# A change to a kernel

A Trainium2 kernel in raw Bass. Each change is traced through the code before it is run; then its result is given, and at the end why.

## The inputs

From the reference program:

~~~python
D_MODEL = 2048
BATCH = 1
SEQ = 256
DEPTH = 2
MIX_WIDTH = D_MODEL
HEAD_DIM = 128
ATTN_WIDTH = MIX_WIDTH // 2
N_HEADS = ATTN_WIDTH // HEAD_DIM
POOL_WIDTH = MIX_WIDTH - ATTN_WIDTH
POOL_WINDOWS = (2, 4, 8, 16)
N_POOL_GROUPS = len(POOL_WINDOWS)
POOL_GROUP = POOL_WIDTH // N_POOL_GROUPS
IN_WIDTH = 3 * ATTN_WIDTH + POOL_WIDTH
DILATED_CONFIGS = ((128, 1), (512, 4), (2048, 16))
Q_BLOCK = 64
ROPE_DIM = HEAD_DIM // 4
ROPE_THETA = 500000.0
D_FF = 4 * D_MODEL
EPS = 1e-6
NEG_BIG = -1e30
kernel_name = "hybrid_dilated_attn_multiscale_pool_encoder"
_drawn_inputs = setup_inputs
def setup_inputs(seed: int = 0) -> dict:
    key = jax.random.key(seed)
    ks = jax.random.split(key, 16)
    f32 = jnp.float32
    def gain(k, n):
        return 1.0 + 0.05 * jax.random.normal(k, (DEPTH, n), f32)
    x = jax.random.normal(ks[0], (BATCH, SEQ, D_MODEL), f32)
    positions = jnp.broadcast_to(jnp.arange(SEQ, dtype=jnp.int32), (BATCH, SEQ))
    return {
        "x": x,
        "positions": positions,
        "g_mix_pre": gain(ks[1], D_MODEL),
        "w_in": jax.random.normal(ks[2], (DEPTH, D_MODEL, IN_WIDTH), f32) * D_MODEL ** -0.5,
        "g_attn_out": gain(ks[3], ATTN_WIDTH),
        "w_pool": jax.random.normal(ks[4], (DEPTH, N_POOL_GROUPS, POOL_GROUP, POOL_GROUP), f32) * POOL_GROUP ** -0.5,
        "pool_scale": 1.0 + 0.1 * jax.random.normal(ks[5], (DEPTH, POOL_WIDTH), f32),
        "g_pool_out": gain(ks[6], POOL_WIDTH),
        "w_out": jax.random.normal(ks[7], (DEPTH, MIX_WIDTH, D_MODEL), f32) * MIX_WIDTH ** -0.5,
        "g_mix_post": gain(ks[8], D_MODEL),
        "g_ffn_pre": gain(ks[9], D_MODEL),
        "w_up": jax.random.normal(ks[10], (DEPTH, D_MODEL, D_FF), f32) * D_MODEL ** -0.5,
        "w_down": jax.random.normal(ks[11], (DEPTH, D_FF, D_MODEL), f32) * D_FF ** -0.5,
        "g_ffn_post": gain(ks[12], D_MODEL),
    }
def setup_inputs(seed=0):
    import zlib
    import numpy as np
    out = dict(_drawn_inputs(seed))
    spreads = {}
    factors = {}
    for name, (base, spread) in spreads.items():
        noise = np.random.default_rng([zlib.crc32(name.encode()), seed]).standard_normal(out[name].shape)
        drawn = base * np.exp(spread * noise) if base else spread * noise
        out[name] = __import__('jax').numpy.asarray(drawn.astype(out[name].dtype))
    for name, factor in factors.items():
        out[name] = (out[name] * factor).astype(out[name].dtype)
    return out
~~~

## The kernel

This version passes the check below. Parts that the changes do not touch are left out, as marked.

~~~python
import numpy as np
import concourse.bass as bass
from concourse import mybir
F32 = mybir.dt.float32
F32R = mybir.dt.float32r
I32 = mybir.dt.int32
ALU = mybir.AluOpType
ACT = mybir.ActivationFunctionType
AX = mybir.AxisListType
P = 128
D = 2048
SEQ = 256
DEPTH = 2
T = SEQ // P
HALF_W = D // 2
HEADS = HALF_W // 128
WINDOWS = (2, 4, 8, 16)
GROUP = HALF_W // len(WINDOWS)
D_FF = 4 * D
ROPE = 32
# ... lines 21 to 23 left out
CH = 512
KT = D // P
PAIRS = 4
FF_GROUPS = D_FF // D
UNITS_A = 8
CHUNKS = D // CH
# ... lines 30 to 45 left out
SQ_H2 = 12
SQ_F = 20
SQ_LAYER = 28
# ... lines 49 to 61 left out
EDGE = max(WINDOWS) // 2
RING = 2 * PAIRS
# ... lines 64 to 69 left out
SEVEN_AT = (0, PAIRS, RING, RING + PAIRS)
# ... lines 71 to 73 left out
def seven_no(l, g, j, n):
    return ((l * WIDE_LAYER) + g * 2 + j) * len(SEVEN_AT) + n
# ... lines 76 to 82 left out
def build(nc, x_in, positions, g_mix_pre, w_in, g_attn_out, w_pool, pool_scale, g_pool_out,
          w_out, g_mix_post, g_ffn_pre, w_up, w_down, g_ffn_post, out):
    top = [((nc.sbuf_base + 31) // 32) * 32]
    def region(nbytes):
        at = top[0]
        top[0] += (nbytes + 31) // 32 * 32
        assert top[0] <= nc.sbuf_usable_end, top[0]
        return at
    def at(name, shape, dtype, offset):
        return nc.alloc_sbuf_tensor_at(name, shape, dtype, offset=offset)
    def own(name, shape, dtype=F32):
        return at(name, shape, dtype, region(4 * int(np.prod(shape[1:]))))
    r_x = region(4 * T * D)
    x = at("x", [P, T, D], F32, r_x)
    kept_sums = at("kept_sums", [P, T, SHARED, CH], F32, r_x)
    x_kept = nc.dram_tensor("x_kept", (DEPTH, T, P, D), F32, kind="Internal").ap()
    raw = own("raw", [P, RAW, 2 * CH])
    w_hi = own("w_hi", [P, RING, 2 * CH], F32R)
    w_lo = own("w_lo", [P, RING, 2 * CH], F32R)
    r_h = region(2 * 4 * KT * SEQ)
# ... lines 103 to 110 left out
    r_f = region(2 * 4 * KT * SEQ)
    f_hi = at("f_hi", [P, KT, SEQ], F32R, r_f)
    f_lo = at("f_lo", [P, KT, SEQ], F32R, r_f + 4 * KT * SEQ)
    wp_hi = at("wp_hi", [P, len(WINDOWS) * 2, GROUP], F32R, r_f)
    wp_lo = at("wp_lo", [P, len(WINDOWS) * 2, GROUP], F32R, r_f + 4 * (KT + 8) * SEQ)
# ... lines 116 to 122 left out
    r_acc = region(4 * T * D)
    acc = at("acc", [P, T, D], F32, r_acc)
    pooled_all = at("pooled_all", [P, 2 * len(WINDOWS), SEQ], F32, r_acc)
    pooled_hi = at("pooled_hi", [P, 2 * len(WINDOWS), SEQ], F32R, r_acc)
    tmp_i = at("tmp_i", [P, T, SEQ], I32, r_acc + 4 * D)
    tmp = [at(f"tmp{n}", [P, T, SEQ], F32, r_acc + 4 * D + 2048 * (n + 1)) for n in range(3)]
    r_qkv = region(4 * 6 * T * CH)
    assert r_qkv == r_acc + 4 * T * D
    proj = at("proj", [P, UNITS_A, T, CH], F32, r_acc + 4 * D)
    r_pooled = r_acc + 4 * D + 4 * 6 * T * CH
    pooled = at("pooled", [P, 2 * len(WINDOWS), SEQ], F32, r_pooled)
    pooled_lo = at("pooled_lo", [P, 2 * len(WINDOWS), SEQ], F32R, r_pooled)
    junk = at("junk", [P, CH], F32, r_qkv + 4 * T * CH)
    h_f = at("h_f", [P, T, 4, P], F32, r_qkv + 8 * T * CH)
    act_f = at("act_f", [P, T, CH], F32, r_qkv)
    r_post = region(4 * D)
    post_row = at("post_row", [P, D], F32, r_post)
    w_pool_s = at("w_pool_s", [P, len(WINDOWS) * 2, GROUP], F32, r_post)
    r_xg = region(4 * XG_SLOTS * CH)
# ... lines 142 to 158 stand in the diff
    gains_half = own("gains_half", [P, 3, DEPTH + 1, KT // 2])
    gain = own("gain", [P, G_LAYER])
    cos_t = own("cos_t", [P, T, ROPE // 2])
    sin_t = own("sin_t", [P, T, ROPE // 2])
    pos_i = own("pos_i", [P, T], I32)
    ss_x = own("ss_x", [P, T, CHUNKS])
    ss_post = own("ss_post", [P, T, CHUNKS])
    mean_sq = own("mean_sq", [P, 12])
    rstd = own("rstd", [P, 12])
    neg_max = own("neg_max", [P, HEADS, T])
    den = own("den", [P, HEADS, T])
    rden = own("rden", [P, HEADS, T])
    minus_half = own("minus_half", [P, 2])
    minus_one = own("minus_one", [P, 1])
    ones = own("ones", [P, 1])
    warm = own("warm", [P, 1])
    rt = [own(f"rt{n}", [P, T, ROPE // 2]) for n in range(6)]
    rt_i = own("rt_i", [P, T, ROPE // 2], I32)
    pos_f = own("pos_f", [P, T])
    freq = own("freq", [P, ROPE // 2])
# ... lines 179 to 181 left out
    t_bank = [nc.alloc_psum_tensor(f"t_bank{n}", [P, CH], F32) for n in range(2)]
    o_bank = nc.alloc_psum_tensor("o_bank", [P, CH], F32)
    ssa_bank = nc.alloc_psum_tensor("ssa_bank", [P, CH], F32)
    sem = nc.alloc_semaphore
# ... lines 186 to 203 left out
    sq_done, mean_ready, rstd_ready = sem("sq_done"), sem("mean_ready"), sem("rstd_ready")
    x_squared = sem("x_squared")
    post_ready, last_ready = sem("post_ready"), sem("last_ready")
    third_done = sem("third_done")
    s_step, s_hi_made, s_lo_made = sem("s_step"), sem("s_hi_made"), sem("s_lo_made")
# ... lines 209 to 214 stand in the diff
                                                         sem("gains_ready"), sem("gain_ready"))
    ident_made, table_step, count_ready, bias_ready = (sem("ident_made"), sem("table_step"),
                                                      sem("count_ready"), sem("bias_ready"))
# ... lines 218 to 252 left out
    with nc.Block() as block:
        @block.sync
        def _(sp):
# ... lines 256 to 284 left out
            def load_group(l, g, last=False):
# ... lines 286 to 292 left out
                low = g * D + HALF_W
# ... lines 294 to 348 left out
            for t in range(T):
                for c in range(CHUNKS):
                    sp.wait_ge(x_ready, 16 * DEPTH + t * CHUNKS + c + 1)
# ... lines 352 to 354 left out
        def _(pe):
            def pair(t, p, hu, half, hi, lo, k0, bank, first, last, result):
                slot = half * PAIRS + p
                begin, end = first and p == 0, last and p == PAIRS - 1
# ... lines 359 to 374 left out
            def unit(hu, result, hi, lo, before=None, tokens_first=False):
                for n in range(4):
                    t, half = (n // 2, n % 2) if tokens_first else (n % 2, n // 2)
# ... lines 378 to 382 left out
            def turned_unit(hu, result, before=None):
                for n in range(4):
                    b, half = n % 2, n // 2
                    if half == 0:
                        pe.wait_ge(acc_free[b], result + 1)
                    for p in range(PAIRS):
# ... lines 389 to 391 left out
                        if b == 0:
                            pe.wait_ge(lo_made, (hu + half) * PAIRS + p + 1 + RAW)
# ... lines 394 to 457 left out
            def first_pair(t, s):
                half, p = s // PAIRS, s % PAIRS
# ... lines 460 to 486 left out
            for l in range(DEPTH):
# ... lines 488 to 564 left out
                def mix_values(c):
# ... lines 566 to 571 left out
                    for e in range(2):
                        h = 2 * c + e
                        pe.wait_ge(tb_free[e], l * 8 + 2 * c + 2)
                        for kt in range(T):
                            mm = pe.matmul(o_bank[:, e * SEQ:(e + 1) * SEQ],
# ... lines 577 to 633 left out
                def turn_f(t):
                    pe.wait_ge(f_ready, l * 32 + t + 1)
                    for j in range(4):
                        tr = pe.transpose(t_bank[t][:, h_cols(j)], act_f[:, t, h_cols(j)],
                                          ident[:, :])
                    tr.then_inc(tb_done[t], 1)
                def three(bank, xh, xl, wh, wl, start, stop):
                    pe.matmul(bank, xh, in_turn(wh), start=start, stop=False)
                    pe.matmul(bank, xh, in_turn(wl), start=False, stop=False)
                    return pe.matmul(bank, xl, in_turn(wh), start=False, stop=stop)
                def bank_free(t, c, j, result):
                    pe.wait_ge(acc_free[t], result + (c if j else 1))
                def seven(g, j, n, hu, result):
                    i = SEVEN_AT[n]
                    no, s0, s1 = seven_no(l, g, j, n), i % RING, i % RING + 1
                    k0, k1 = K_ORDER[i], K_ORDER[i + 1]
                    first, end = n == 0, n == len(SEVEN_AT) - 1
# ... lines 651 to 656 stand in the diff
                    if first and not (isinstance(g, int) and l + g + j == 0):
                        pe.wait_ge(shared_free, shared_done(l, g, j))
                    pe.wait_ge(lo_made, (hu + i // PAIRS) * PAIRS + 2 + RAW)
                    three(ssa_bank[:, :], sh[:, 2, :], sl[:, 2, :], w_hi[:, s0, right],
# ... lines 661 to 667 stand in the diff
                    if first:
# ... lines 669 to 683 stand in the diff
                        if i in SEVEN_AT:
                            seven(g, j, SEVEN_AT.index(i), hu, result)
                        if i - i % 2 in SEVEN_AT:
                            continue
                        pe.wait_ge(lo_made, (hu + i // PAIRS) * PAIRS + i % PAIRS + 1 + RAW)
                        if j == 0:
                            pe.wait_ge(flo_made, l * 32 + g * 8 + kt // 2 + 1)
                        for t in range(T):
                            for c in range(2):
# ... lines 693 to 695 left out
                                mm = three(acc_pair[t][:, c, :], f_hi[:, kt, h_cols(t)],
# ... lines 697 to 700 left out
                                elif i == SLOTS - 1 and t == 0:
                                    mm.then_inc(acc_done, 1)
                                elif i == SLOTS - 1:
                                    mm.then_inc(third_done, 1)
                def group(g, first, last):
                    hu = hu0 + HU_F + g * HU_GROUP
                    r = a0 + ACC_F + g * (2 * CHUNKS)
                    if first:
# ... lines 709 to 718 left out
                    with pe.Fori(2 if first else 0, CHUNKS) as u:
                        turned_unit(hu + u * 2, r + u)
                    def down_last(n, p):
                        if (n, p) in ((2, 3), (3, 2), (3, 3)) and l < DEPTH - 1:
# ... lines 723 to 735 left out
        def _(act):
            def split_hi(hu, half, which=range(PAIRS)):
                for p in which:
                    act.wait_ge(raw_loaded[p], hu * 16 + 16)
                    act.wait_ge(w_used, hu * PAIRS + p + 1)
                    act.copy(w_hi[:, half * PAIRS + p, :], raw[:, p, :]).then_inc(hi_made, 1)
            def side_hi(n, hu, which=range(PAIRS)):
                for p in which:
# ... lines 744 to 746 left out
                    act.copy(w_hi[:, PAIRS + p, :], raw_side[:, p, :]).then_inc(hi_made, 1)
            def h_hi_pair(bank, g, dst):
                for n in range(2):
                    for j in (2 * n, 2 * n + 1):
                        hi = act.mul(dst[:, j, :], bank[:, h_cols(j)],
                                     gain[:, g + j:g + j + 1])
                    hi.then_inc(h_hi_made, 1)
            def stationary_hi(i, dst, slot, k):
                act.wait_ge(xg_ready, i + 1)
                act.copy(dst, xg[:, slot, :].rearrange("p (k n) -> p k n", k=k)).then_inc(st_hi, 1)
            def h_chunks(l, h, which):
                for i in which:
                    t, c = i // CHUNKS, i % CHUNKS
                    act.wait_ge(tb_done[i % 2], l * TB_LAYER + (0, TB_H2)[h] + i // 2 + 1)
                    h_hi_pair(t_bank[i % 2], (G_MIX, G_FFN)[h] + 4 * c,
                              h_hi[:, 4 * c:4 * c + 4, h_cols(t)])
            def h_squares(l, h, t, which=range(CHUNKS)):
                for c in which:
# ... lines 765 to 769 left out
                    if h or i:
                        act.wait_ge(sq_done, l * SQ_LAYER + (0, SQ_H2)[h] + i)
                    act.activation(junk[:, :], x[:, t, c_cols(c)], ACT.Square,
                                   accum_out=ss_x[:, t, c:c + 1]).then_inc(sq_done, 1)
# ... lines 774 to 799 left out
            def h_first(t):
                act.wait_ge(h_f_ready, t + 1)
                act.copy(h_hi[:, 0:4, h_cols(t)], h_f[:, t, :, :]).then_inc(h_hi_made, 2)
# ... lines 803 to 808 left out
            act.copy(warm[:, :], ones[:, :]).then_inc(warm_done, 1)
# ... lines 810 to 833 left out
            for l in range(DEPTH):
# ... lines 835 to 849 left out
                act.copy(rstd_row[:, :], o_bank[:, 0:SEQ]).then_inc(row_ready, 1)
# ... lines 851 to 874 left out
                def y_parts(g):
# ... lines 876 to 884 left out
                    for m in range(2):
                        col = G_POOL + 2 * g + m
                        hi = act.mul(f_hi[:, 8 + 2 * g + m, :],
                                     s_bank[g % 2][:, m * SEQ:(m + 1) * SEQ], gain[:, col:col + 1])
                    hi.then_inc(y_hi_made, 1)
# ... lines 890 to 897 left out
                def take_qk(c):
                    for e in range(2):
                        act.wait_ge(tb_done[e], l * TB_LAYER + TB_QK + 2 * c + 1)
                        act.copy(qk_hi[:, e, :], t_bank[e][:, :]).then_inc(qk_hi_made, 1)
                def exponentials(c):
                    for e in range(2):
                        h = 2 * c + e
                        act.wait_ge(max_ready, l * HEADS + h + 1)
                        for t in range(T):
                            ex = act.activation(probs[:, e, t, :], probs[:, e, t, :], ACT.Exp,
                                                bias=neg_max[:, h, t:t + 1],
# ... lines 909 to 916 left out
                def take_probs_t(c):
                    for e in range(2):
                        act.wait_ge(tb_done[e], l * TB_LAYER + TB_QK + 2 * c + 2)
                        act.copy(probs_t[:, e, :, :],
                                 t_bank[e][:, :].rearrange("p (k n) -> p k n", k=2)
# ... lines 922 to 927 left out
                for c in range(CHUNKS):
# ... lines 929 to 933 left out
                    act.activation(o_sq[:, :], o_bank[:, :], ACT.Square).then_inc(o_squared, 1)
# ... lines 935 to 946 left out
                def post_square(base, n, result, t, c):
                    act.wait_ge(acc_free[t], 1 + result + 1)
                    act.wait_ge(sq_done, l * SQ_LAYER + base + n)
                    act.activation(junk[:, :], acc[:, t, ld(c * CH, CH)], ACT.Square,
                                   accum_out=ss_post[:, t, ld(c, 1)]).then_inc(sq_done, 1)
# ... lines 952 to 970 left out
                def f_chunk_hi(t):
                    act.wait_ge(tb_done[t], l * TB_LAYER + TB_F + 1)
                    act.copy(f_out(f_hi, 0, t), t_bank[t][:, :].rearrange("p (k n) -> p k n", k=4)
                             ).then_inc(fhi_made, 1)
                def turned_hi(g, u, b):
                    act.wait_ge(f_ready, l * 32 + g * 8 + u * 2 + b + 1)
                    act.copy(f_part(f_hi, u, b),
                             act_f[:, b, :].rearrange("p (k n) -> p k n", k=2)
                             ).then_inc(fhi_made, 1)
                def s_rest(g, n):
# ... lines 981 to 992 stand in the diff
                    elif u == 2:
                        split_hi(hu + 2, 0, (0, 1))
# ... lines 995 to 999 left out
                    if (u, 0) in SEVEN_UNIT:
                        split_hi(hu + 3, 1, (0, 1, 2))
                        s_rest(g, SEVEN_UNIT.index((u, 0)))
# ... lines 1003 to 1012 stand in the diff
                        h_first_unit(l, 1, hu)
                        split_hi(hu + 2, 0)
                        f_chunk_hi(0)
                        split_hi(hu + 3, 1, (0, 1, 2))
                        activate(l, 1)
                        split_hi(hu + 3, 1, (3,))
                        f_chunk_hi(1)
# ... lines 1020 to 1025 stand in the diff
                            turned_unit(g, u, hu + u * 2)
                    else:
                        for u in range(CHUNKS):
# ... lines 1029 to 1032 left out
                    seven_hi(g, 0, 2, hu + 10, 0)
                    seven_hi(g, 0, 3, hu + 11, 1)
                    if not last:
                        for n in range(PAIR_HALVES):
                            seven_hi(g, 1, n, hu + 12 + n, n % 2)
                        split_hi(hu + 16, 0)
                        split_hi(hu + 17, 1)
                        return
                    split_hi(hu + 12, 0)
# ... lines 1042 to 1047 stand in the diff
                    act.wait_ge(q_step, 16 * (l + 1))
                    act.dma_start(x[:, 1, :], x_kept[l, 1]).then_inc(x_back[1], 16)
                    r = a0 + ACC_F + g * 8 + CHUNKS
# ... lines 1051 to 1058 left out
                    if l < DEPTH - 1:
# ... lines 1060 to 1066 left out
                    if l < DEPTH - 1:
                        split_hi(hu + HU_GROUP + 1, 1, (0,))
                        h_chunks(l + 1, 0, (3,))
                    act.wait_ge(sq_done, (l + 1) * SQ_LAYER)
# ... lines 1071 to 1075 left out
        def _(dve):
            def split_lo(hu, half, which=range(PAIRS), src=raw):
                for p in which:
                    dve.wait_ge(hi_made, hu * PAIRS + p + 1)
                    slot = half * PAIRS + p
                    dve.tensor_tensor(w_lo[:, slot, :], src[:, p, :],
                                      w_hi[:, slot, :].bitcast(F32), ALU.subtract
                                      ).then_inc(lo_made, 1)
# ... lines 1084 to 1093 left out
            def add_posts(l, h, which):
                for i in which:
# ... lines 1096 to 1105 left out
                    elif (l, i) == (DEPTH, 2 * CHUNKS - 1):
# ... lines 1107 to 1119 left out
            def h_chunks(l, h, which):
                for i in which:
                    t, c = i // CHUNKS, i % CHUNKS
                    g = (G_MIX, G_FFN)[h] + 4 * c
                    for n in range(2):
                        dve.wait_ge(h_hi_made, h_pair(l, h, i) + 2)
                        for j in (2 * n, 2 * n + 1):
                            lo = dve.scalar_tensor_tensor(
# ... lines 1128 to 1143 left out
            def mean_x(l, h, t):
                if h or t == 0:
                    dve.wait_ge(sq_done, l * SQ_LAYER + (0, SQ_H2)[h] + 4 + 4 * t)
# ... lines 1147 to 1167 left out
            dve.memset(gains_d[:, :, DEPTH, :], 0.0).then_inc(setup_done, 1)
            dve.memset(gains_half[:, :, DEPTH, :], 0.0).then_inc(setup_done, 1)
# ... lines 1170 to 1186 left out
            def h_chunk(t, c):
                for n in range(2):
                    dve.wait_ge(h_hi_made, 2 * (2 * c + t) + 2)
                    for j in (2 * n, 2 * n + 1):
                        g = G_MIX + 4 * c + j
                        lo = dve.scalar_tensor_tensor(
# ... lines 1193 to 1226 left out
            def other_gains():
                dve.wait_ge(gains_turned, 2)
                half = KT // 2
# ... lines 1230 to 1235 left out
                def half_rows(n):
                    return ssa_bank[:, (2 + n) * KT:(3 + n) * KT].rearrange("p (l k) -> p l k", l=DEPTH)
                for n in (0, 2):
                    dve.tensor_copy(gains_half[:, n, 0:DEPTH, :], half_rows(n)).then_inc(gains_ready, 1)
                dve.wait_ge(gains_ready, 4)
                dve.tensor_tensor(gains_half[:, 1, 0:DEPTH, :], half_rows(1),
                                  gains_half[:, 2, 0:DEPTH, :], ALU.mult).then_inc(gains_ready, 1)
# ... lines 1243 to 1247 left out
            for l in range(DEPTH):
# ... lines 1249 to 1270 left out
                def turned_u(pos, b):
                    g = 2 * (pos - 1) + b
                    result_stands(dve, b, a0 + pos, hu0 + 2 * pos + 1)
# ... lines 1274 to 1278 left out
                def pool_rows(g):
# ... lines 1280 to 1285 left out
                    lo, hi, now = 0, wide_row, u
                    for n in range(g + 1):
                        near, far = ((1, 0), (1, 1), (2, 2), (4, 4))[n]
                        lo, hi = lo + near, hi - far
                        nxt = u_sum[n % 2]
                        u_do(dve.tensor_tensor(nxt[:, :, lo:hi], now[:, :, lo - near:hi - near],
                                               now[:, :, lo + far:hi + far], ALU.add))
                        now = nxt
                    part = pooled_all[:, 2 * g:2 * g + 2, :]
                    u_do(dve.tensor_tensor(part, now[:, :, EDGE:EDGE + SEQ],
                                           over_count[:, g, None, :].to_broadcast([P, 2, SEQ]),
                                           ALU.mult))
                    dve.tensor_tensor(
                        pooled[:, 2 * g:2 * g + 2, :].rearrange("p k (a n) -> p k n a", a=2),
                        part.rearrange("p k (n a) -> p k n a", a=2),
                        inner.rearrange("p k (n a) -> p k n a", a=2), ALU.subtract
                        ).then_inc(pooled_made, 1)
                def pooled_rest(g):
                    dve.wait_ge(pooled_hi_made, l * 4 + g + 1)
                    dve.tensor_tensor(pooled_lo[:, 2 * g:2 * g + 2, :], pooled[:, 2 * g:2 * g + 2, :],
                                      pooled_hi[:, 2 * g:2 * g + 2, :].bitcast(F32), ALU.subtract
                                      ).then_inc(pooled_ready, 1)
                def pool_weights_lo(g):
                    dve.wait_ge(wp_hi_made, l * 4 + g + 1)
                    dve.tensor_tensor(wp_lo[:, 2 * g:2 * g + 2, :], w_pool_s[:, 2 * g:2 * g + 2, :],
                                      wp_hi[:, 2 * g:2 * g + 2, :].bitcast(F32), ALU.subtract
                                      ).then_inc(pooled_ready, 1)
                u_do(dve.memset(u_t[:, :, 0:EDGE], 0.0))
                u_do(dve.memset(u_t[:, :, EDGE + SEQ:], 0.0))
                for pos in range(1, 6):
# ... lines 1316 to 1321 stand in the diff
                        pooled_rest(pos - 2)
                        pool_weights_lo(pos - 2)
                    if pos > 2:
                        split_lo(hu0 + pos * 2 + 3, 1)
                    else:
                        turned_u(pos, 0)
                        split_lo(hu0 + pos * 2 + 3, 1, (0, 1, 2))
                        turned_u(pos, 1)
                        split_lo(hu0 + pos * 2 + 3, 1, (3,))
# ... lines 1331 to 1333 left out
                for t in range(T):
# ... lines 1335 to 1342 left out
                    for n, (a, b) in enumerate(((x1, cs), (x2, sn), (x2, cs), (x1, sn))):
                        dve.tensor_tensor(rope_tmp[:, n], a, b, ALU.mult).then_inc(rope_step, 1)
                    dve.wait_ge(rope_step, step + 4)
                    dve.tensor_tensor(x1, rope_tmp[:, 0], rope_tmp[:, 1], ALU.subtract
# ... lines 1347 to 1350 left out
                def y_rest(g):
                    dve.wait_ge(y_hi_made, l * 4 + g + 1)
                    for m in range(2):
                        col = G_POOL + 2 * g + m
                        lo = dve.scalar_tensor_tensor(
                            f_lo[:, 8 + 2 * g + m, :], s_bank[g % 2][:, m * SEQ:(m + 1) * SEQ],
                            gain[:, col:col + 1], f_hi[:, 8 + 2 * g + m, :].bitcast(F32),
                            ALU.mult, ALU.subtract)
# ... lines 1359 to 1374 left out
                def qk_rest(c):
                    for e in range(2):
                        dve.wait_ge(qk_hi_made, l * HEADS + 2 * c + e + 1)
                        dve.tensor_tensor(qk_lo[:, e, :], t_bank[e][:, :],
                                          qk_hi[:, e, :].bitcast(F32), ALU.subtract
                                          ).then_inc(tb_free[e], 1)
                def masked_scores(c):
                    for e in range(2):
# ... lines 1383 to 1386 left out
                        dve.scalar_tensor_tensor(
                            probs[:, e].rearrange("p t n -> p (t n)"), s_bank[e][:, :],
                            float(P) ** -0.5, bias[:, :, :].rearrange("p t n -> p (t n)"),
# ... lines 1390 to 1405 left out
                dve.wait_ge(bias_ready, 1)
# ... lines 1407 to 1435 left out
                def mean_post(base, n, col, t):
                    dve.wait_ge(sq_done, l * SQ_LAYER + base + n + 1)
# ... lines 1438 to 1463 left out
                def f_chunk_lo(t):
                    dve.wait_ge(fhi_made, l * 32 + t + 1)
                    dve.tensor_tensor(f_out(f_lo, 0, t),
                                      t_bank[t][:, :].rearrange("p (k n) -> p k n", k=4),
                                      f_out(f_hi, 0, t).bitcast(F32), ALU.subtract
                                      ).then_inc(flo_made, 1)
# ... lines 1470 to 1480 left out
                def turned_lo(g, u, b):
                    dve.wait_ge(fhi_made, l * 32 + g * 8 + u * 2 + b + 1)
                    dve.tensor_tensor(f_part(f_lo, u, b),
                                      act_f[:, b, :].rearrange("p (k n) -> p k n", k=2),
                                      f_part(f_hi, u, b).bitcast(F32), ALU.subtract
                                      ).then_inc(flo_made, 1)
                def down_sum(g, c, t, first, bank):
                    dst = halves(acc[:, t, ld(c * CH, CH)])
                    over_mean = rstd[:, COL_X2 + t:COL_X2 + t + 1]
                    if first:
# ... lines 1491 to 1499 left out
                def wide_sums(g, j, first):
                    result = a0 + ACC_F + g * 8 + CHUNKS + 2 * j
                    hu = hu0 + HU_F + g * HU_GROUP + 2 * CHUNKS + PAIR_HALVES * j
                    for t in range(T):
                        for c in range(2):
                            if t == 0:
                                dve.wait_ge(acc_done, result + c + 1)
                            elif c == 0:
# ... lines 1508 to 1510 left out
                            down_sum(g, 2 * j + c, t, first, acc_pair[t][:, c, :])
                def s_sums(g, n):
                    no = 4 * ((l * FF_GROUPS + g) * len(SEVEN_AT) + n)
# ... lines 1514 to 1517 left out
                    dve.tensor_tensor(out[:, 2, :], z[:, 0, h_cols(0)], z[:, 0, h_cols(1)],
                                      ALU.subtract).then_inc(s_step, 1)
                    dve.wait_ge(s_step, no + 2)
                    dve.tensor_tensor(out[:, 1, :], out[:, 0, :], z[:, 0, h_cols(0)], ALU.subtract
                                      ).then_inc(s_step, 1)
                    dve.wait_ge(s_step, no + 3)
                    dve.tensor_tensor(out[:, 3, :], z[:, 1, h_cols(0)], out[:, 1, :], ALU.subtract
                                      ).then_inc(s_step, 1)
                def s_rest(g, n):
                    dve.wait_ge(s_hi_made, (l * FF_GROUPS + g) * len(SEVEN_AT) + n + 1)
# ... lines 1528 to 1561 stand in the diff
                        dve.wait_ge(x_saved, 16 * T * (l + 1))
                    dve.wait_ge(t_used, 3 * seven_no(l, g, j, len(SEVEN_AT)) - 1)
                    for k, bank in enumerate((ssa_bank, t_bank[0], t_bank[1], o_bank)):
                        dst = kept_sums[:, 1 - j, k, :]
                        if first:
                            dve.tensor_copy(dst, bank[:, :]).then_inc(shared_free, 1)
                        else:
                            dve.tensor_tensor(dst, bank[:, :], dst, ALU.add
                                              ).then_inc(shared_free, 1)
                def combine(j, which):
# ... lines 1572 to 1585 left out
                    elif which == 1:
# ... lines 1587 to 1589 left out
                    elif which == 2:
# ... lines 1591 to 1598 left out
                def wide_pair(g, j, first, last=False):
                    hu = hu0 + HU_F + g * HU_GROUP + 2 * CHUNKS + PAIR_HALVES * j
                    seven_lo(g, j, 2, hu + 2, 0)
# ... lines 1602 to 1610 stand in the diff
                        split_lo(nxt, 0, (2,))
                        wide_sums(g, j, first)
# ... lines 1613 to 1623 stand in the diff
                        if u == CHUNKS - 1:
                            seven_lo(g, 0, 0, hu + u * 2 + 2, 0)
                        else:
# ... lines 1627 to 1629 left out
                        if first and u > 1:
# ... lines 1631 to 1633 left out
                            split_lo(hu + u * 2 + 3, 1, (0,))
                        turned_lo(g, u, 0)
                        if (u, 0) in SEVEN_UNIT:
# ... lines 1637 to 1642 stand in the diff
                        if (u, 0) in SEVEN_UNIT:
                            s_rest(g, SEVEN_UNIT.index((u, 0)))
                        if u < CHUNKS - 1:
                            split_lo(hu + u * 2 + 3, 1, (3,))
                        turned_lo(g, u, 1)
                        if (u, 1) in SEVEN_UNIT:
# ... lines 1649 to 1655 stand in the diff
                        f_chunk_lo(0)
                        split_lo(hu + 3, 1)
                        f_chunk_lo(1)
# ... lines 1659 to 1666 left out
                    if first:
                        dve.wait_ge(rstd_ready, T + l * RS_LAYER + RS_X2 + T)
                    wide_pair(g, 0, first, last)
                    if not last:
                        wide_pair(g, 1, first)
# ... lines 1672 to 1681 left out
                    for c in range(CHUNKS - 1):
                        for t in range(T):
                            dve.wait_ge(sq_done, l * SQ_LAYER + SQ_F + ff_order(t, c) + 1)
# ... lines 1685 to 1697 left out
                    if l < DEPTH - 1:
# ... lines 1699 to 1702 left out
                    if l == DEPTH - 1:
                        last_gain(l, 0, 1, a0 + ACC_F + g * 8 + CHUNKS + c)
                    if l < DEPTH - 1:
                        h_chunks(l + 1, 0, (2,))
                    mean_post(SQ_F, ff_order(1, c), COL_POST2, 1)
                    if l < DEPTH - 1:
# ... lines 1709 to 1713 left out
            add_posts(DEPTH, 0, range(4, 8))
        @block.gpsimd
        def _(pool):
            def stationary_lo(i, hi, lo, slot, k):
                pool.wait_ge(st_hi, i + 1)
                pool.tensor_tensor(lo, xg[:, slot, :].rearrange("p (k n) -> p k n", k=k),
                                   hi.bitcast(F32), ALU.subtract).then_inc(st_lo, 1)
# ... lines 1721 to 1728 left out
            def post_gain(l, h, t, c):
                pool.wait_ge(sq_done, l * SQ_LAYER + (SQ_F, SQ_B2)[h]
# ... lines 1731 to 1753 left out
            def rope_tables():
                ang, theta_c, r, turns, p1, p2 = (a[:, :, :] for a in rt)
                q = rt_i[:, :, :]
                half = ROPE // 2
# ... lines 1758 to 1802 left out
            def bias_table():
# ... lines 1804 to 1824 left out
                pool.sem_inc(bias_ready, 1)
            def count_rows():
# ... lines 1827 to 1834 left out
                pool.sem_inc(count_ready, 1)
# ... lines 1836 to 1864 left out
def kernel(**inputs):
# ... lines 1866 to 1869 left out
    for name in _INS:
        a = np.ascontiguousarray(inputs[name])
        arrays[f"in_{name}"] = a
        args.append(nc.dram_tensor(f"in_{name}", a.shape, mybir.dt.from_np(a.dtype),
                                   kind="ExternalInput").ap())
# ... lines 1875 to 1878 left out
~~~

## The check

Each version is built for the chip and then run in the instruction-level simulator with its race detector on. The run must end, and the outputs must be finite and agree with the reference within bounds. A version can fail by a data race, a semaphore race, a deadlock, NaN or inf, wrong values, a read of memory that it has not written, or a refusal by the build. The simulator fills memory that was never written with NaN and refuses most reads of bytes that still belong to an earlier tile.

## Change 1, to the kernel above

~~~diff
--- before.py
+++ after.py
@@ -142,17 +142,21 @@
     xg = at("xg", [P, XG_SLOTS, CH], F32, r_xg)
     rope_tmp = at("rope_tmp", [P, 4, 4, 4, ROPE // 2], F32, r_xg)
     raw_side = at("raw_side", [P, RAW, 2 * CH], F32, r_h + 16384)
-    t_hi = at("t_hi", [P, 3, CH], F32R, r_qkv + 12 * CH)
-    t_sum = at("t_sum", [P, 3, CH], F32, r_qkv + 24 * CH)
-    t_lo = at("t_lo", [P, 3, CH], F32R, r_qkv + 24 * CH)
+    r_tables = region(4 * (T * SEQ + len(WINDOWS) * SEQ))
+    bias = at("bias", [P, T, SEQ], F32, r_tables)
+    over_count = at("over_count", [P, len(WINDOWS), SEQ], F32, r_tables + 4 * T * SEQ)
+    tables = at("tables", [P, 3 * CH], F32, r_tables)
+    tables_kept = nc.dram_tensor("tables_kept", (P, 3 * CH), F32, kind="Internal").ap()
+    r_t = ((r_qkv + 12 * CH, r_qkv + 24 * CH), (r_qkv, r_tables))
+    t_hi = [at(f"t_hi{n}", [P, 3, CH], F32R, hi) for n, (hi, _) in enumerate(r_t)]
+    t_sum = [at(f"t_sum{n}", [P, 3, CH], F32, low) for n, (_, low) in enumerate(r_t)]
+    t_lo = [at(f"t_lo{n}", [P, 3, CH], F32R, low) for n, (_, low) in enumerate(r_t)]
     r_s = ((r_qkv + 36 * CH, r_qkv + 40 * CH), (r_qkv + 44 * CH, r_xg), (r_xg + 4 * CH, r_post),
            (r_post + 4 * CH, r_post + 8 * CH))
     s_hi = [at(f"s_hi{n}", [P, 4, P], F32R, hi) for n, (hi, _) in enumerate(r_s)]
     s_sum = [at(f"s_sum{n}", [P, 4, P], F32, low) for n, (_, low) in enumerate(r_s)]
     s_lo = [at(f"s_lo{n}", [P, 4, P], F32R, low) for n, (_, low) in enumerate(r_s)]
     ident = own("ident", [P, P])
-    bias = own("bias", [P, T, SEQ])
-    over_count = own("over_count", [P, len(WINDOWS), SEQ])
     rows_mix = at("rows_mix", [2 * KT, P], F32, r_f)
     rows_others = at("rows_others", [5 * KT, P], F32, r_f + 4 * P)
     gains_d = own("gains_d", [P, 2, DEPTH + 1, KT])
@@ -209,6 +213,7 @@
     t_step, t_third = sem("t_step"), sem("t_third")
     t_hi_made, t_lo_made, t_used = sem("t_hi_made"), sem("t_lo_made"), sem("t_used")
     shared_free, q_step = sem("shared_free"), sem("q_step")
+    tables_saved, tables_back = sem("tables_saved"), sem("tables_back")
     x_saved, x_back = sem("x_saved"), [sem(f"x_back{t}") for t in range(T)]
     f_ready, fhi_made, flo_made = sem("f_ready"), sem("fhi_made"), sem("flo_made")
     setup_done, gains_turned, gains_ready, gain_ready = (sem("setup_done"), sem("gains_turned"),
@@ -651,6 +656,7 @@
                     left, right = c_cols(0), c_cols(1)
                     early, late = h_cols(0), h_cols(1)
                     sh, sl = s_hi[n], s_lo[n]
+                    th, tl = t_hi[n % 2], t_lo[n % 2]
                     if j == 0:
                         pe.wait_ge(flo_made, l * 32 + g * 8 + k1 // 2 + 1)
                         pe.wait_ge(s_lo_made, (l * FF_GROUPS + g) * len(SEVEN_AT) + n + 1)
@@ -661,7 +667,14 @@
                           w_lo[:, s0, right], first, end)
                     three(t_bank[0][:, :], f_hi[:, k0, early], f_lo[:, k0, early], w_hi[:, s0, left],
                           w_lo[:, s0, left], first, end).then_inc(w_used, 1)
+                    def shared_products():
+                        pe.wait_ge(t_lo_made, no + 1)
+                        three(t_bank[1][:, :], sh[:, 0, :], sl[:, 0, :], th[:, 0, :], tl[:, 0, :],
+                              first, end).then_inc(t_used, 1)
+                        three(o_bank[:, :], sh[:, 1, :], sl[:, 1, :], th[:, 1, :], tl[:, 1, :],
+                              first, end).then_inc(t_used, 1)
                     if first:
+                        shared_products()
                         bank_free(0, 0, j, result)
                     three(acc_pair[0][:, 0, :], f_hi[:, k1, early], f_lo[:, k1, early],
                           w_hi[:, s1, left], w_lo[:, s1, left], first, False)
@@ -669,15 +682,12 @@
                         bank_free(0, 1, j, result)
                     three(acc_pair[0][:, 1, :], sh[:, 3, :], sl[:, 3, :], w_hi[:, s1, right],
                           w_lo[:, s1, right], first, False).then_inc(w_used, 1)
-                    pe.wait_ge(t_lo_made, no + 1)
-                    three(t_bank[1][:, :], sh[:, 0, :], sl[:, 0, :], t_hi[:, 0, :], t_lo[:, 0, :],
-                          first, end).then_inc(t_used, 1)
-                    three(o_bank[:, :], sh[:, 1, :], sl[:, 1, :], t_hi[:, 1, :], t_lo[:, 1, :],
-                          first, end).then_inc(t_used, 1)
                     if first:
                         bank_free(1, 0, j, result)
+                    else:
+                        shared_products()
                     three(acc_pair[1][:, 0, :], f_hi[:, k1, late], f_lo[:, k1, late],
-                          t_hi[:, 2, :], t_lo[:, 2, :], first, False).then_inc(t_used, 1)
+                          th[:, 2, :], tl[:, 2, :], first, False).then_inc(t_used, 1)
                 def down_wide(g, j, hu, result):
                     for i in range(SLOTS):
                         slot, kt = i % RING, K_ORDER[i]
@@ -981,12 +991,16 @@
                     act.wait_ge(s_step, 4 * ((l * FF_GROUPS + g) * len(SEVEN_AT) + n) + 4)
                     act.copy(s_hi[n][:, :, :], s_sum[n][:, :, :]).then_inc(s_hi_made, 1)
                 def seven_hi(g, j, n, hu, half):
+                    act.wait_ge(t_third, seven_no(l, g, j, n) + 1)
+                    split_hi(hu, half, (0, 1))
+                    sums_hi(g, j, n)
+                    split_hi(hu, half, (2, 3))
+                def sums_hi(g, j, n):
                     no = seven_no(l, g, j, n)
-                    act.wait_ge(t_third, no + 1)
-                    split_hi(hu, half, (0, 1))
+                    if (j, n) == (0, 1):
+                        act.wait_ge(flo_made, l * 32 + g * 8 + 8)
                     act.wait_ge(t_step, 3 * no + 3)
-                    act.copy(t_hi[:, :, :], t_sum[:, :, :]).then_inc(t_hi_made, 1)
-                    split_hi(hu, half, (2, 3))
+                    act.copy(t_hi[n % 2][:, :, :], t_sum[n % 2][:, :, :]).then_inc(t_hi_made, 1)
                 def turned_unit(g, u, hu):
                     if u == CHUNKS - 1:
                         seven_hi(g, 0, 0, hu + 2, 0)
@@ -1003,10 +1017,16 @@
                         split_hi(hu + 3, 1, (3,))
                     elif u < CHUNKS - 1:
                         split_hi(hu + 3, 1)
+                    elif u == CHUNKS - 1:
+                        act.wait_ge(t_third, seven_no(l, g, 0, 1) + 1)
+                        split_hi(hu + 3, 1, (0, 1))
                     turned_hi(g, u, 1)
                     if u == CHUNKS - 1:
                         s_rest(g, 3)
-                        seven_hi(g, 0, 1, hu + 3, 1)
+                        if isinstance(g, int) and g == 0:
+                            act.wait_ge(sq_done, l * SQ_LAYER + SQ_H2 + 8)
+                        sums_hi(g, 0, 1)
+                        split_hi(hu + 3, 1, (2, 3))
                 def group(g, first, last):
                     hu = hu0 + HU_F + g * HU_GROUP
                     if first:
@@ -1020,6 +1040,10 @@
                         act.wait_ge(x_ready, l * 16 + 16)
                         for t in range(T):
                             act.dma_start(x_kept[l, t], x[:, t, :]).then_inc(x_saved, 16)
+                        if l == 0:
+                            act.wait_ge(count_ready, 1)
+                            act.wait_ge(bias_ready, 1)
+                            act.dma_start(tables_kept[:, :], tables[:, :]).then_inc(tables_saved, 16)
                         for u in range(1, CHUNKS):
                             if u > 1:
                                 h_squares(l, 1, u - 2)
@@ -1042,6 +1066,8 @@
                     act.wait_ge(t_used, 3 * seven_no(l, g, 0, len(SEVEN_AT)))
                     act.dma_start(post_row[:, :], g_ffn_post[ld(l, 1), :].to_broadcast([P, D])
                                   ).then_inc(post_row_loaded, 16)
+                    if l < DEPTH - 1:
+                        act.dma_start(tables[:, :], tables_kept[:, :]).then_inc(tables_back, 16)
                     side_hi(2 * l, hu + 13)
                     split_hi(hu + HU_GROUP - 2, 0)
                     side_hi(2 * l + 1, hu + HU_GROUP - 1)
@@ -1316,6 +1342,8 @@
                     if pos >= 2:
                         if (l, pos) == (0, 2):
                             dve.wait_ge(count_ready, 1)
+                        elif pos == 2:
+                            dve.wait_ge(tables_back, 16 * l)
                         pool_rows(pos - 2)
                     split_lo(hu0 + pos * 2 + 2, 0)
                     if pos >= 2:
@@ -1528,34 +1556,40 @@
                     dve.tensor_tensor(s_lo[n][:, :, :], s_sum[n][:, :, :],
                                       s_hi[n][:, :, :].bitcast(F32), ALU.subtract
                                       ).then_inc(s_lo_made, 1)
-                def seven_lo(g, j, n, hu, half, between=None):
+                def weight_sums(g, j, n, hu):
                     no = seven_no(l, g, j, n)
                     top_l, top_r = raw[:, 0, c_cols(0)], raw[:, 0, c_cols(1)]
                     low_l, low_r = raw[:, 1, c_cols(0)], raw[:, 1, c_cols(1)]
-                    again = not (isinstance(g, int) and l + g + j + n == 0)
+                    out = t_sum[n % 2]
+                    again = not (isinstance(g, int) and l + g + j == 0 and n < 2)
                     if again:
-                        dve.wait_ge(t_used, 3 * no - 2)
+                        dve.wait_ge(t_used, 3 * no - 5)
+                    elif n == 1:
+                        dve.wait_ge(tables_saved, 16)
                     dve.wait_ge(raw_loaded[0], hu * 16 + 16)
-                    dve.tensor_tensor(t_sum[:, 0, :], top_r, top_l, ALU.subtract
+                    dve.tensor_tensor(out[:, 0, :], top_r, top_l, ALU.subtract
                                       ).then_inc(t_step, 1)
                     dve.wait_ge(raw_loaded[1], hu * 16 + 16)
                     dve.tensor_tensor(top_r, low_r, top_r, ALU.subtract).then_inc(t_third, 1)
                     dve.wait_ge(t_step, 3 * no + 1)
                     if again:
-                        dve.wait_ge(t_used, 3 * no - 1)
-                    dve.tensor_tensor(t_sum[:, 1, :], low_r, t_sum[:, 0, :], ALU.subtract
+                        dve.wait_ge(t_used, 3 * no - 4)
+                    dve.tensor_tensor(out[:, 1, :], low_r, out[:, 0, :], ALU.subtract
                                       ).then_inc(t_step, 1)
                     dve.wait_ge(t_step, 3 * no + 2)
                     if again:
-                        dve.wait_ge(t_used, 3 * no)
-                    dve.tensor_tensor(t_sum[:, 2, :], low_l, t_sum[:, 1, :], ALU.subtract
+                        dve.wait_ge(t_used, 3 * no - 3)
+                    dve.tensor_tensor(out[:, 2, :], low_l, out[:, 1, :], ALU.subtract
                                       ).then_inc(t_step, 1)
+                def sums_lo(g, j, n):
+                    dve.wait_ge(t_hi_made, seven_no(l, g, j, n) + 1)
+                    dve.tensor_tensor(t_lo[n % 2][:, :, :], t_sum[n % 2][:, :, :],
+                                      t_hi[n % 2][:, :, :].bitcast(F32), ALU.subtract
+                                      ).then_inc(t_lo_made, 1)
+                def seven_lo(g, j, n, hu, half):
+                    weight_sums(g, j, n, hu)
                     split_lo(hu, half, (0, 1))
-                    dve.wait_ge(t_hi_made, no + 1)
-                    dve.tensor_tensor(t_lo[:, :, :], t_sum[:, :, :], t_hi[:, :, :].bitcast(F32),
-                                      ALU.subtract).then_inc(t_lo_made, 1)
-                    if between is not None:
-                        between()
+                    sums_lo(g, j, n)
                     split_lo(hu, half, (2, 3))
                 def shared_sums(g, j, first):
                     if first and j == 0:
@@ -1602,9 +1636,16 @@
                     seven_lo(g, j, 3, hu + 3, 1)
                     nxt = hu + PAIR_HALVES
                     if j == 0 and not last:
-                        seven_lo(g, 1, 0, nxt, 0, between=lambda: shared_sums(g, j, first))
+                        weight_sums(g, 1, 0, nxt)
+                        split_lo(nxt, 0, (0, 1))
+                        sums_lo(g, 1, 0)
+                        shared_sums(g, j, first)
+                        split_lo(nxt, 0, (2, 3))
+                        weight_sums(g, 1, 1, nxt + 1)
                         wide_sums(g, j, first)
-                        seven_lo(g, 1, 1, nxt + 1, 1)
+                        split_lo(nxt + 1, 1, (0, 1))
+                        sums_lo(g, 1, 1)
+                        split_lo(nxt + 1, 1, (2, 3))
                     elif j == 0:
                         split_lo(nxt, 0, (0, 1))
                         shared_sums(g, j, first)
@@ -1613,11 +1654,11 @@
                         split_lo(nxt, 0, (3,))
                         split_lo(nxt + 1, 1, src=raw_side)
                     else:
-                        split_lo(nxt, 0)
+                        split_lo(nxt, 0, (0, 1))
                         shared_sums(g, j, first)
-                        split_lo(nxt + 1, 1, (0, 1))
+                        split_lo(nxt, 0, (2, 3))
                         wide_sums(g, j, first)
-                        split_lo(nxt + 1, 1, (2, 3))
+                        split_lo(nxt + 1, 1)
                 def group(g, first, last):
                     hu = hu0 + HU_F + g * HU_GROUP
                     def turned_unit(u):
@@ -1637,6 +1678,9 @@
                             s_sums(g, SEVEN_UNIT.index((u, 0)))
                         if u < CHUNKS - 1:
                             split_lo(hu + u * 2 + 3, 1, (1,))
+                        if u == CHUNKS - 1:
+                            weight_sums(g, 0, 1, hu + u * 2 + 3)
+                            split_lo(hu + u * 2 + 3, 1, (0, 1))
                         turned_square(g, u, 1)
                         if u < CHUNKS - 1:
                             split_lo(hu + u * 2 + 3, 1, (2,))
@@ -1649,7 +1693,8 @@
                             s_sums(g, SEVEN_UNIT.index((u, 1)))
                         if u == CHUNKS - 1:
                             s_rest(g, 3)
-                            seven_lo(g, 0, 1, hu + u * 2 + 3, 1)
+                            sums_lo(g, 0, 1)
+                            split_lo(hu + u * 2 + 3, 1, (2, 3))
                     if first:
                         h_first_unit(l, 1, hu)
                         split_lo(hu + 2, 0)
~~~

### Trace

1. Hunks in order.
- Allocation: `bias` and `over_count` share `r_tables` (4·(512+1024) = 6144 B), aliased as `tables`. DRAM `tables_kept` is new. `t_hi/t_sum/t_lo` become two sets; set 1 has hi at `r_qkv` and sum/lo at `r_tables`.
- Semaphores: `tables_saved`, `tables_back`.
- PE `seven`: picks set `n % 2`; `shared_products` (`t_bank[1]`, `o_bank`, `t_lo_made`, `t_used`) runs early when `first`.
- ACT: `sums_hi` split out, with a `flo_made` wait; `turned_unit` splits the (0,1) step and adds a `sq_done` wait; DMAs save and restore `tables`.
- DVE: `tables_back` wait before `pool_rows`; `seven_lo` split into `weight_sums` and `sums_lo`, `t_used` thresholds lowered by 3; `wide_pair` and `turned_unit` reordered.

2. Space and operands. `r_tables` replaces two `own` regions of 2048 B and 4096 B, so SBUF does not grow. `t_sum[1]` is 3·512·4 = 6144 B, an exact fit. The DMAs are fp32 to fp32, SBUF and DRAM only, with increments of 16. The two new semaphores are small against the 256 on the core that the Trainium skill's "Trainium Kernel Development and Optimization" gives, of which some are reserved; the full count is not printed.

3. What lies under `t_hi[1]`? It covers `r_qkv`+0..6144. `act_f` holds 0..4096, `junk` holds 4096..6144, and `t_hi[0]` starts at 6144.
- `act_f` readers: `turned_lo(g,3,1)` is the last and brings `flo_made` to l·32+g·8+8, which `sums_hi` awaits for (j,n)=(0,1). ACT's own `turned_hi(g,3,1)` finished earlier, because `turned_lo` waits on its `fhi_made`. Later writes (0,3), (1,1), (1,3) follow that wait in ACT's stream.
- `junk` writers: group 0 runs `h_squares(l,1,u-2)` for u=2,3, eight squares; the count before square i is `SQ_H2`+i, so all are done at l·28+20, the value awaited for g=0.

4. When do `act_f` and `junk` get rewritten while PE may still read `t_hi[1]`? The last odd read of a group is `acc_pair[1][:,0]` in seven (1,3). The next group's `turned_square` writes `act_f` only after that group's up matmuls, which follow in PE's stream. The Trainium skill's "TensorE: Matmul & The Clock Gate" states matmuls complete in program order, so their completion signal covers the read. The waits inside `turned_square` are left out. In the last group ACT waits `t_used >= 3*seven_no(l,g,0,4)`, all twelve increments, before any later `post_square`.

5. `t_used` thresholds. Each seven still increments three times, in order: slot 0, slot 1, slot 2. Seven no−2, the previous user of the same set, gives 3no−5, 3no−4, 3no−3, matching the three waits. For no=2 these are 1, 2, 3; for no=5, 10, 11, 12. With four sevens per (g,j), parity of `no` equals parity of `n`, and the previous seven of that parity is always no−2. For no=0,1 `again` is false. `t_hi` is covered as well: `sums_hi` waits `t_step >= 3no+3`, issued by DVE after it saw 3no−3.

6. Does the lower threshold uncover reads of `raw`? `weight_sums` waits `raw_loaded[0]` and `[1]` itself. The overwrite of `top_r` is still signalled by `t_third`, and ACT waits for it before `split_hi(hu+3,1,(0,1))`. The `split_lo` of slots 0, 1 follows `hi_made`. Between the first and second DVE instruction (read of `top_r`, then overwrite) the lines are unchanged.

7. Save of the tables. ACT waits `count_ready` and `bias_ready`, then reads `tables`. The first overwrite is `weight_sums(0,0,1)` at l=0, behind `tables_saved >= 16`. Layer-0 DVE reads of `bias` and `over_count` lie in the mixer, and DVE has since waited on many results that depend on them. `tables_kept` is written once and only read afterwards. The restore is issued after `t_used` counts that descend from DVE's `tables_saved` wait, so the read of DRAM follows the write.

8. Restore. The DMA comes after `t_used >= 3*seven_no(l,g,0,4)`, which covers PE's reads of `t_lo[1]`; `sums_lo` and `sums_hi` precede those reads through `t_lo_made`. The last group runs no j=1 sevens on ACT (`if not last`), so nothing rewrites the set. At l=1, pos=2 DVE waits `tables_back >= 16`, one DMA in flight. `pool_rows` and later `masked_scores` are both DVE. At l=1 no=`seven_no(1,0,0,1)` overwrites the tables after their last use, and no restore is needed.

9. Cycle at u=3 of the turned unit?
- DVE: `weight_sums(0,1)`, `split_lo(hu+9,1,(0,1))`, `turned_square(3,1)`, `turned_lo(3,1)`, `s_rest(3)`, `sums_lo`, `split_lo(2,3)`.
- ACT: `t_third`, `split_hi(0,1)`, `turned_hi(3,1)`, `s_rest(3)`, `sums_hi`, `split_hi(2,3)`.
The orders match pair by pair. `split_hi(hu+9,·,p)` needs `w_used` from the half two back, the second half of unit u=3. PE releases it during its b=1 pass, which needs `acc_free[1]` from unit 2 and `lo_made` of hu+7, both earlier on DVE. `t_used` 3no−5.. belongs to the previous group. `flo_made`=+8 needs only `fhi_made`, issued before `sums_hi`. `hi_made` and `lo_made` keep slot order 0,1,2,3. No cycle forms.

10. Cycle in `wide_pair`, j=0, not last? DVE (1,0) needs seven (0,2) finished; ACT's `split_hi(nxt,0,(0,1))` needs slots 0, 1 released by seven (0,2) too. `shared_sums` needs seven (0,3), whose `t_lo_made` came earlier. `split_lo(nxt,0,(2,3))` needs slots 2, 3 released in the j=0 pass, needing nothing later from DVE. `weight_sums(1,1)` needs (0,3) complete and `raw_loaded` for nxt+1, freed by `split_lo(nxt,0,(0,1))`. `wide_sums` needs the rest of j=0, fed by hu+3. PE seven (1,0) waits `shared_free`, `t_lo_made`, then `acc_free`, in the order DVE produces them. The j=1 branch only moves splits within the same order.

11. PSUM on PE. The early `shared_products` comes after `pe.wait_ge(shared_free, shared_done(l,g,j))`, which, after the first wide pass of a layer, frees all four shared banks; each bank keeps its own `start` flag. `shared_sums` waits 3·no_end−1, the `o_bank` increment of n=3, still second. For the very first seven, `t_bank[1]` and `o_bank` are now written before `bank_free(0,0)`; `t_bank[1]` was last read by `f_chunk_lo(1)`, covered by the `flo_made` and `s_lo_made` waits at the top of `seven`, and `t_lo_made` comes later still on DVE.

12. Semaphore ambiguity. `tables_saved` and `tables_back` each see a single DMA. `t_third`, `t_step`, `t_hi_made`, `t_lo_made` keep one producer each, in rising `no`. The new `sq_done` wait counts ACT's own increments. `flo_made` is awaited at a value its single producer reaches in order.

13. Weighing. No printed line yields a fault. The riskiest new access is the copy into `t_hi[1]` over `act_f` and `junk`, closed by `act.wait_ge(flo_made, l * 32 + g * 8 + 8)` and the `SQ_H2 + 8` wait; next is the table overlay, closed by `tables_saved` and `tables_back`. The remaining doubt is a race through omitted waits in `turned_square`. The forecast is a pass.

Verdict before the run: it passes the check (chance of passing: 66 in 100).

### Result

The version read memory that it had not written, or went out of bounds.

~~~text
RuntimeError: Attempt to read data for sbuf tensor tables_91 (id: 48) accessed memory that's potentially conflicting with
  - bias_89 (line 92, 
~~~

## Trying a fix

The message, cut after "line 92,", says a read through `tables_91` (id 48) met bytes that conflict with `bias_89`; 92 is the `alloc_sbuf_tensor_at` line in `at`. The change lays `tables` over `bias` and `over_count`, all at `r_tables`. The tables are written under the latter two names; no line writes `tables` before `act.dma_start(tables_kept[:, :], tables[:, :])`, its only read. The two waits order that read but do not change the owner of the bytes. The restore has the mirror slip: it writes `tables`, then layer 1 reads `over_count` and `bias`. A repair must move each table under its own name, both ways. Writing the tables through `tables` would also touch every reader, so both DMAs are split and both counts become 32.

~~~diff
--- before.py
+++ after.py
@@ -146,6 +146,5 @@
     bias = at("bias", [P, T, SEQ], F32, r_tables)
     over_count = at("over_count", [P, len(WINDOWS), SEQ], F32, r_tables + 4 * T * SEQ)
-    tables = at("tables", [P, 3 * CH], F32, r_tables)
-    tables_kept = nc.dram_tensor("tables_kept", (P, 3 * CH), F32, kind="Internal").ap()
+    tables_kept = nc.dram_tensor("tables_kept", (P, T + len(WINDOWS), SEQ), F32, kind="Internal").ap()
     r_t = ((r_qkv + 12 * CH, r_qkv + 24 * CH), (r_qkv, r_tables))
     t_hi = [at(f"t_hi{n}", [P, 3, CH], F32R, hi) for n, (hi, _) in enumerate(r_t)]
@@ -1044,5 +1043,7 @@
                             act.wait_ge(count_ready, 1)
                             act.wait_ge(bias_ready, 1)
-                            act.dma_start(tables_kept[:, :], tables[:, :]).then_inc(tables_saved, 16)
+                            act.dma_start(tables_kept[:, 0:T, :], bias[:, :, :]).then_inc(tables_saved, 16)
+                            act.dma_start(tables_kept[:, T:T + len(WINDOWS), :], over_count[:, :, :]
+                                          ).then_inc(tables_saved, 16)
                         for u in range(1, CHUNKS):
                             if u > 1:
@@ -1068,5 +1069,7 @@
                                   ).then_inc(post_row_loaded, 16)
                     if l < DEPTH - 1:
-                        act.dma_start(tables[:, :], tables_kept[:, :]).then_inc(tables_back, 16)
+                        act.dma_start(bias[:, :, :], tables_kept[:, 0:T, :]).then_inc(tables_back, 16)
+                        act.dma_start(over_count[:, :, :], tables_kept[:, T:T + len(WINDOWS), :]
+                                      ).then_inc(tables_back, 16)
                     side_hi(2 * l, hu + 13)
                     split_hi(hu + HU_GROUP - 2, 0)
@@ -1344,5 +1347,5 @@
                             dve.wait_ge(count_ready, 1)
                         elif pos == 2:
-                            dve.wait_ge(tables_back, 16 * l)
+                            dve.wait_ge(tables_back, 32 * l)
                         pool_rows(pos - 2)
                     split_lo(hu0 + pos * 2 + 2, 0)
@@ -1566,5 +1569,5 @@
                         dve.wait_ge(t_used, 3 * no - 5)
                     elif n == 1:
-                        dve.wait_ge(tables_saved, 16)
+                        dve.wait_ge(tables_saved, 32)
                     dve.wait_ge(raw_loaded[0], hu * 16 + 16)
                     dve.tensor_tensor(out[:, 0, :], top_r, top_l, ALU.subtract
~~~

Each DMA now reads or writes a table under the name its users carry, so neither the save nor the layer 1 reads meet a foreign owner. Space stays at 6144 bytes in SBUF, and the DRAM copy holds the same 6 rows of 256. Both semaphores count two DMAs, and the waits ask for 32, the full total. The remaining risk is a race that the early stop hid, chiefly over `act_f` and `junk` through left-out waits. Chance of passing: 77 in 100.

The patched version passed the check.

The run confirms that the aliased save was the fault met; no run tested the restore's split alone, and the patched version was not run on a chip. The patch quiets the ownership check: the same bytes move, as two DMAs each way. No reordering of the change is given up. "must move each table under its own name" is too strong, since one shared name throughout would do. Who writes the tables was guessed from left-out lines.

## Why change 1 failed

The rule comes from the check's description: most reads of bytes that still belong to an earlier tile are refused; semaphores order the read without changing the owner. Before the change `bias` and `over_count` each had a region of its own. The overlay on `r_x` was protected by its names: `x` is saved and restored as `x`, and `kept_sums` is first written by `tensor_copy`. Only the checker objects: the alias addresses the same fp32 bytes behind the same waits.

The trace in hindsight. Step 7 went wrong: "ACT waits `count_ready` and `bias_ready`, then reads `tables`." It tested only the order and assumed that the bytes may be read under another name. Step 1 had noted "aliased as `tables`", and no step asked who writes `tables` before its first read. The diff showed it: `tables` occurs in its allocation, as source of the save, and as destination of the later restore, so its first access is a read.

Step 8 made the same omission in reverse: it checked `tables_back >= 16` but not the names, although the restore writes `tables` while `pool_rows` reads `over_count` and `masked_scores` reads `bias`. Step 13's "No printed line yields a fault" is therefore false, and "closed by `tables_saved` and `tables_back`" holds for order only. The byte counts in steps 2 and 3 and the `t_used` thresholds in step 5 recount correctly. Step 3's list of what lies under `t_hi[1]` is incomplete, without bearing on the failure: `proj` starts at `r_acc + 4 * D`, 8192 bytes below `r_qkv`, is 32768 bytes long, and so covers those bytes too.

Step 10 also has a false clause, without bearing on the failure. PE's seven (1,0) waits `shared_free` before `t_lo_made`, but DVE runs `sums_lo(g, 1, 0)` before `shared_sums(g, j, first)`, so the waits are not "in the order DVE produces them".

To carry over. When a change lays a new tensor name over SBUF bytes that other tensors own, list the accesses of the new name and the old ones and check that each read finds bytes last written under its own name, since the simulator refuses most other reads however well semaphores order them. A save to DRAM and its restore should use the names under which the bytes were written and are read again.
